# A change to a kernel

A Trainium2 kernel in raw Bass. Each change is traced through the code before it is run; then its result is given, and at the end why.

## The inputs

From the reference program:

~~~python
D_MODEL = 1024
BATCH = 1
SEQ = 128
DEPTH = 1
DEC_BATCH = 1
DEC_SEQ = 512
PAST_LEN = 128
GRID_W = 64
SSD_EXPAND = 2
SSD_D_INNER = SSD_EXPAND * D_MODEL
SSD_HEADDIM = 64
SSD_HEADS = SSD_D_INNER // SSD_HEADDIM
SSD_GROUPS = 8
D_STATE = 128
CONV_W = 5
CHUNK = 128
XBC_DIM = SSD_D_INNER + 2 * SSD_GROUPS * D_STATE
N_HEADS = 16
N_KV_HEADS = 4
HEAD_DIM = D_MODEL // N_HEADS
Q_BLOCK = 128
ROPE_THETA = 10000.0
N_KEYS = 128
N_EXPERTS = N_KEYS * N_KEYS
PEER_HEADS = 8
PEER_TOPK = 16
PEER_DQ = 256
TOK_BLOCK = 128
EPS = 1e-6
IN_SIZES = (SSD_D_INNER, XBC_DIM, SSD_HEADS, SSD_HEADS, N_HEADS * HEAD_DIM,
            N_KV_HEADS * HEAD_DIM, N_KV_HEADS * HEAD_DIM, D_MODEL, D_MODEL)
IN_DIM = SSD_D_INNER + XBC_DIM + 2 * SSD_HEADS + N_HEADS * HEAD_DIM + 2 * N_KV_HEADS * HEAD_DIM + 2 * D_MODEL
kernel_name = "hybrid_ssd_gqa_peer_diffusion_step"
~~~

The reference program's inputs, by name, type and shape:

~~~text
x_prompt: float32 [1, 128, 1024]
x_sample: float32 [1, 512, 1024]
cache_k: float32 [1, 1, 128, 4, 64]
cache_v: float32 [1, 1, 128, 4, 64]
state_ssm_fwd: float32 [1, 1, 32, 64, 128]
state_ssm_bwd: float32 [1, 1, 32, 64, 128]
c: float32 [1, 1024]
c_ctx: float32 [1024]
w_ada: float32 [1, 1024, 6144]
b_ada: float32 [1, 6144]
norm1_w: float32 [1, 1024]
norm2_w: float32 [1, 1024]
w_in: float32 [1, 1024, 9792]
conv_w: float32 [1, 5, 4096]
conv_b: float32 [1, 4096]
a_log_f: float32 [1, 32]
a_log_b: float32 [1, 32]
dt_bias_f: float32 [1, 32]
dt_bias_b: float32 [1, 32]
d_skip: float32 [1, 32]
ssd_norm_w: float32 [1, 2048]
w_ssd_out: float32 [1, 2048, 1024]
q_norm_w: float32 [1, 64]
k_norm_w: float32 [1, 64]
w_attn_out: float32 [1, 1024, 1024]
w_o: float32 [1, 1024, 1024]
w_pq: float32 [1, 1024, 2048]
peer_keys: float32 [1, 8, 2, 128, 128]
peer_u: float32 [1, 16384, 1024]
peer_v: float32 [1, 16384, 1024]
final_norm_w: float32 [1024]
~~~

## The kernel

This version passes the check below. Parts that the changes do not touch are left out, as marked.

~~~python
from contextlib import ExitStack
import concourse.bass as bass
from concourse import mybir
F32 = mybir.dt.float32
F32R = mybir.dt.float32r
U32 = mybir.dt.uint32
ALU = mybir.AluOpType
ACT = mybir.ActivationFunctionType
AX = mybir.AxisListType
P = 128
D = 1024
KD = D // P
T = 640
NT = T // P
TH = T // 2
EPS = 1e-6
UC = 256
HEADS, HP, NS, GROUPS = 32, 64, 128, 8
HPG = HEADS // GROUPS
DI = HEADS * HP
NH, NKV, HD = 16, 4, 64
# ... lines 22 to 25 left out
TS = NTS * P
TD = T - TS
# ... lines 28 to 56 left out
        self.nc, self.K = nc, K
    def load(self, sp, n, slot):
        K = self.K
# ... lines 60 to 64 left out
        K = self.K
# ... lines 66 to 70 left out
        K = self.K
# ... lines 72 to 81 left out
def phase_modulate(nc, K, ctx):
    S = Stream(nc, K)
    sem = K.phase_semaphores(ctx)
    sb = lambda n, s, d=F32: ctx.enter_context(nc.sbuf_tensor(n, s, d))
# ... lines 86 to 93 left out
    ssq = sb("ssq", [P, NT])
# ... lines 95 to 105 left out
    sq_done = sem("m_sq"); ms_done = sem("m_ms"); rt_done = sem("m_rt"); rstd_done = sem("m_rstd")
# ... lines 107 to 237 left out
def phase_tokens(nc, K, ctx):
    S = Stream(nc, K)
    sem = K.phase_semaphores(ctx)
    sb = lambda n, s, d=F32: ctx.enter_context(nc.sbuf_tensor(n, s, d))
    PAIRS = N_TOK // 2
    QH, KH = 8, NKV
    PARTS = (3, 4, 2, 5)
    ps = [ctx.enter_context(nc.psum_tensor(f"t_ps{t}", [P, 2 * UC], F32)) for t in range(NT)]
# ... lines 246 to 259 left out
    ss = [sb(f"q_ss{i}", [P, QH]) for i in range(2)]
# ... lines 261 to 287 left out
    with nc.Block() as block:
        @block.sync
        def _(sp):
# ... lines 291 to 326 left out
            for j in range(4):
                for i in range(2):
                    sp.dma_start(K.gates[0:2, i * D + j * UC:i * D + (j + 1) * UC], b_row[32 * j:32 * j + 2, i * UC:(i + 1) * UC]).then_inc(g_out, 16)
# ... lines 330 to 344 left out
        def _(act):
            def square(i, t):
                act.wait_ge(mm_done, NT * i + t + 1)
                n = (QH if i < 2 else KH) * HD
                nc.scalar.activation(sq[t % 2][:, 0:n], ps[t][:, 0:n], ACT.Square).then_inc(sq_done, 1)
                if i == 2:
                    nc.scalar.activation(K.vals[:, t, :], ps[t][:, n:2 * UC], ACT.Copy).then_inc(v_done, 1)
            def root(i, t):
                c = NT * i + t
                act.wait_ge(ms_done, c + 1)
                n = QH if i < 2 else KH
                nc.scalar.activation(ss[c % 2][:, 0:n], ss[c % 2][:, 0:n], ACT.Sqrt).then_inc(rt_done, 1)
            def evacuate(g):
                n = turn[g]
                act.wait_ge(tr_done, n + 1)
# ... lines 360 to 365 left out
                nc.scalar.activation(out, ps_t[n % 2][:, :, :], ACT.Copy).then_inc(tr_ev, 1)
# ... lines 367 to 376 left out
            for i in range(PAIRS):
# ... lines 378 to 389 left out
                if i == 0:
                    act.wait_ge(ada_used, 2)
                    nc.scalar.activation(row[:, :], ps_row[:, :], ACT.Copy).then_inc(row_ev, 1)
# ... lines 393 to 403 left out
        def _(dve):
# ... lines 405 to 410 left out
            def normed(i, t):
# ... lines 412 to 415 left out
                dve.wait_ge(sq_done, c + 1)
                link(nc.vector.tensor_reduce(s, heads(sq[t % 2][:, 0:n * HD]), axis=AX.X, op=ALU.add))
                nc.vector.tensor_scalar(s, s, 1.0 / HD, EPS, ALU.mult, ALU.add).then_inc(ms_done, 1)
                dve.wait_ge(rt_done, c + 1)
# ... lines 420 to 425 left out
                if turn[g] >= 3 and g >= 4:
                    dve.wait_ge(tr_done, turn[g - 3] + 1)
# ... lines 428 to 483 left out
            for i in range(PAIRS):
# ... lines 485 to 488 left out
                if i == 0:
                    dve.wait_ge(small, 32)
                    dve.wait_ge(tr_done, turn[COLS] + 1)
                    for b in range(2):
                        nc.vector.tensor_tensor(modc[:, 8 * b:8 * b + 8, :].rearrange("p (j h) c -> p j h c", h=2),
                                                ps_t[turn[COLS] % 2][:, 2 * b:2 * b + 2, :].rearrange("p h (j x) -> p j h x", j=4)[:, :, :, 0:2],
                                                b_col[:, 24 + 8 * b:32 + 8 * b].rearrange("p (j h) -> p j h", h=2).unsqueeze(3).to_broadcast([P, 4, 2, 2]),
                                                ALU.add).then_inc(modc_done, 1)
                    dve.wait_ge(modc_done, 2)
                    nc.vector.tensor_copy(K.add2[:, :, :], modc[:, 0:8, :]).then_inc(scale_done, 1)
                    nc.vector.tensor_scalar(K.mul2[:, :, :], modc[:, 8:16, :], 1.0, None, ALU.add).then_inc(scale_done, 1)
# ... lines 500 to 506 left out
            nc.vector.tensor_tensor(b_row[:, :], ps_row[:, :], b_row[:, :], ALU.add).then_inc(grow_done, 1)
        @block.tensor
        def _(pe):
# ... lines 510 to 517 left out
            def transposes(g):
# ... lines 519 to 533 left out
                mm.then_inc(tr_done, 1)
# ... lines 535 to 579 left out
def phase_attention(nc, K, ctx):
    S = Stream(nc, K)
    sem = K.phase_semaphores(ctx)
    sb = lambda n, s, d=F32: ctx.enter_context(nc.sbuf_tensor(n, s, d))
    SCALE = float(HD) ** -0.5
    STEPS = [(h, qt) for h in range(NH) for qt in range(NT)]
# ... lines 586 to 612 left out
    with nc.Block() as block:
        @block.sync
        def _(sp):
# ... lines 616 to 622 left out
            for s in range(2):
                sp.wait_ge(xc_out[s], 16 * GROUPS // 2)
# ... lines 625 to 687 left out
        def _(dve):
            dve.wait_ge(par_in, 32)
            def normalise(j):
                dve.wait_ge(exp_done, j + 1)
                nc.vector.reciprocal(rc[:, j:j + 1], sm[:, j:j + 1]).then_inc(rc_done, 1)
                dve.wait_ge(rc_done, j + 1)
                nc.vector.tensor_scalar(probs(j), probs(j), rc[:, j:j + 1], None, ALU.mult).then_inc(pn_done, 1)
            def output(h):
# ... lines 696 to 698 left out
                nc.vector.tensor_copy(K.QT[rows, h // 2, P:T], ps_o[rows, 1, 0:4 * P]).then_inc(oev, 1)
            def convolve(i):
# ... lines 701 to 704 left out
                if w == 0:
# ... lines 706 to 708 left out
                    nc.vector.tensor_scalar(out, taps[:, 0:WC], cw[:, tile, 0:1], cb[:, tile:tile + 1], ALU.mult, ALU.add).then_inc(cv, 1)
                else:
                    dve.wait_ge(cv, 4 * m + w)
                    nc.vector.scalar_tensor_tensor(out, taps[:, w:w + WC], cw[:, tile, w:w + 1], out, ALU.mult,
                                                   ALU.add).then_inc(cv if w < CW - 1 else conv_done, 1)
# ... lines 714 to 730 left out
        def _(act):
            act.wait_ge(zero, 1)
            def evacuate(j):
# ... lines 734 to 738 left out
                nc.scalar.activation(PT[h % 2][:, 0:n, qt * P:(qt + 1) * P], ps_t[:, 0:n, :], ACT.Copy).then_inc(ptev, 1)
            def conv_input(m):
# ... lines 741 to 747 left out
                nc.scalar.activation(cin[:, m % 2, 2 * PAD + TH:2 * PAD + T], ps_p[:, 1, 0:TH], ACT.Copy).then_inc(cin_done, 1)
            def silu(g):
                act.wait_ge(conv_done, 4 * g + 4)
                nc.scalar.activation(xc[g % 2][:, :, :], xc[g % 2][:, :, :], ACT.Silu).then_inc(silu_done, 1)
            for j in range(J + 2):
                if j < J:
# ... lines 754 to 756 left out
                    nc.scalar.activation(probs(j), scores(j), ACT.Exp, bias=nb[:, j:j + 1], scale=SCALE,
                                         accum_out=sm[:, j:j + 1]).then_inc(exp_done, 1)
# ... lines 759 to 768 left out
def phase_attn_out(nc, K, ctx):
    S = Stream(nc, K)
    sem = K.phase_semaphores(ctx)
    sb = lambda n, s, d=F32: ctx.enter_context(nc.sbuf_tensor(n, s, d))
    oT = [sb(f"g_oT{i}", [P, KD, T], F32R) for i in range(2)]
    yb = [sb(f"g_yb{i}", [P, 4, TH]) for i in range(2)]
    ps = [[ctx.enter_context(nc.psum_tensor(f"g_ps{s}{i}", [P, TH], F32)) for i in range(4)] for s in range(2)]
    oh_done = sem("g_oh"); ol_done = sem("g_ol"); mm_done = sem("g_mm"); ev_done = sem("g_ev")
    out_done = [sem("g_out0"), sem("g_out1")]
    with nc.Block() as block:
        @block.sync
        def _(sp):
            for i in range(N_AT):
                S.load(sp, U_AT + i + 3, (i + 1) % 2)
                sp.wait_ge(ev_done, 4 * (i + 1))
                sp.dma_start(K.yb_dram[2 * i:2 * i + 2].rearrange("m p t -> p m t"),
                             yb[i % 2][:, :, :].rearrange("p (m a) t -> p m (a t)", a=2)).then_inc(out_done[i % 2], 16)
# ... lines 786 to 807 left out
        def _(act):
            for q in range(4):
                nc.scalar.activation(oT[0][:, 2 * q:2 * q + 2, :], K.QT[:, 2 * q:2 * q + 2, :], ACT.Copy).then_inc(oh_done, 1)
            for i in range(N_AT):
# ... lines 812 to 814 left out
                for b in range(4):
                    nc.scalar.activation(yb[i % 2][:, b, :], ps[i % 2][b][:, :], ACT.Copy).then_inc(ev_done, 1)
# ... lines 817 to 825 left out
def phase_ssd(nc, K, ctx):
    S = Stream(nc, K)
    sem = K.phase_semaphores(ctx)
    sb = lambda n, s, d=F32: ctx.enter_context(nc.sbuf_tensor(n, s, d))
    pb = lambda n, s: ctx.enter_context(nc.psum_tensor(n, s, F32))
    XW = HPG * HP
    STEPS = GROUPS * NT
    ORDER = [4, 3, 2, 1, 0]
    SLOTQ = STEPS + NT + 1
# ... lines 835 to 837 left out
    xb = [sb(f"s_xb{i}", [P, NT, XW + NS]) for i in range(2)]
    xs = [sb(f"s_xs{i}", [P, 2, XW]) for i in range(2)]
    st = sb("s_st", [P, NT, 2, XW])
    pv = [sb(f"s_pv{i}", [P, 4, 2, XW]) for i in range(2)]
    rT = [sb(f"s_rT{i}", [P, 2, HPG, P]) for i in range(2)]
    E = sb("s_E", [P, HPG, P])
    stl = sb("s_stl", [P, P]); stu = sb("s_stu", [P, P])
# ... lines 845 to 853 stand in the diff
    ps_tr, ps_sc = ps_trs[:, 0:XW + NS], ps_trs[:, XW + NS:XW + 2 * NS]
    par_in = sem("s_par"); xx_in = [sem("s_xx_in0"), sem("s_xx_in1")]; bc_in = [sem(f"s_bc_in{i}") for i in range(3)]
    tr_mm, xb_done, xs_done, st_mm, st_done = sem("s_tr"), sem("s_xb_done"), sem("s_xs_done"), sem("s_stmm"), sem("s_st_done")
    pv_in = [sem("s_pv_in0"), sem("s_pv_in1")]
    pv_done, pv_step, s_out = sem("s_pv_done"), sem("s_pv_step"), sem("s_s_out")
    rT_done, T_mm, sc_mm, E_done, ml_done = sem("s_rT_done"), sem("s_T"), sem("s_sc"), sem("s_E_done"), sem("s_ml")
# ... lines 860 to 866 stand in the diff
        return ap.unsqueeze(len(ap.shape)).to_broadcast(list(ap.shape) + [n])
    def decay(row, c, g):
# ... lines 869 to 875 stand in the diff
        return [u for u, i in pieces_of(q) if i == (NT - 1 if u % 2 == 0 else 3)]
    def split_point(items):
        return (len(items) + 1) // 2
    def ssd_steps(q):
        a = q if q < STEPS else None
        b = q - NT if NT <= q < NT + STEPS else None
        f = q - NT - 1 if NT + 1 <= q < NT + 1 + STEPS else None
        return a, b, f
    with nc.Block() as block:
        @block.sync
        def _(sp):
# ... lines 887 to 899 left out
            def store_states(g):
                sp.wait_ge(st_done, NT * g + NT)
                sp.dma_start(K.out_new_sf[:, 4 * g:4 * g + HPG, :], heads(st[:, 0, 0, :])).then_inc(s_out, 16)
# ... lines 903 to 914 stand in the diff
                    sp.dma_start(K.gate_dram[m], gst[m % 2][:, :, :].rearrange("p a t -> p (a t)")).then_inc(g_out[m % 2], 16)
            load_group(0)
            load_states(0)
            load_group(1)
            S.load(sp, U_ZG + 3, 1)
            for q in range(SLOTQ + 1):
                if q % NT == 0 and 1 <= q // NT and q // NT + 1 < GROUPS:
                    load_group(q // NT + 1)
                if q % NT == 0 and 1 <= q // NT < GROUPS:
                    load_states(q // NT)
                if q % NT == 1 and 1 <= q // NT <= GROUPS:
                    store_states(q // NT - 1)
                if q >= 1:
                    for u, i in pieces_of(q - 1):
                        store_piece(u, i)
                    f = ssd_steps(q - 1)[2]
                    if f is not None:
                        store_y(f)
                    for u in last_pieces(q - 1):
                        if u + 4 <= N_ZG + 2:
                            S.load(sp, U_ZG + u + 4, u % 2)
            sp.wait_ge(s_out, GROUPS * 32)
# ... lines 937 to 943 stand in the diff
            def build_rT(b):
                g, c = b // NT, b % NT
                if b >= 2:
# ... lines 947 to 952 left out
            def carry(g, n):
# ... lines 954 to 964 left out
                nc.gpsimd.tensor_tensor(v[:, to - 1, d, :], v[:, to - 1, d, :], st[:, c, d, :], ALU.add).then_inc(pv_done, 1)
            def skip(b):
                g, c = b // NT, b % NT
# ... lines 968 to 974 stand in the diff
                g, c = b // NT, b % NT
                pool.wait_ge(ml_done, b + 1)
# ... lines 977 to 980 left out
            for q in range(SLOTQ):
                a, b, f = ssd_steps(q)
                if q >= NT - 1 and q - NT + 1 < STEPS:
                    build_rT(q - NT + 1)
                if b is not None:
                    skip(b)
                g, k = (q - 2) // NT, (q - 2) % NT
                if 0 <= g < GROUPS:
# ... lines 989 to 991 left out
                if b is not None:
                    forward_part(b)
        @block.tensor
        def _(pe):
            def transposes(a):
# ... lines 997 to 1004 left out
                for m in range(3):
                    src = xx[g % 2][:, m, :] if m < 2 else bc[g % 3][:, 0, :]
                    mm = nc.tensor.transpose(ps_tr[:, m * P:(m + 1) * P], src[:, c0(c):c0(c) + P], K.ident[:, :])
                mm.then_inc(tr_mm, 1)
            def states(a):
# ... lines 1010 to 1013 left out
                nc.tensor.matmul(ps_st[:, :, :], xb[g % 2][:, c, XW:], xs[a % 2][:, :, :], start=True, stop=True).then_inc(st_mm, 1)
            def between(b):
# ... lines 1016 to 1018 left out
                pe.wait_ge(xb_done, min(b + NT, STEPS))
# ... lines 1020 to 1026 left out
            def outputs(f):
                g, c = f // NT, f % NT
                if f:
                    pe.wait_ge(y_done, f)
# ... lines 1031 to 1040 left out
            def piece(u, i):
# ... lines 1042 to 1045 left out
                if s == 0:
                    n, tc = u // 2 * NT + i, slice(i * P, (i + 1) * P)
                    if n:
                        pe.wait_ge(z_copied, n)
# ... lines 1050 to 1052 left out
                    mm.then_inc(z_mm, 1)
# ... lines 1054 to 1067 left out
            for q in range(SLOTQ):
                a, b, f = ssd_steps(q)
                todo = pieces_of(q)
# ... lines 1071 to 1074 left out
                if b is not None:
                    between(b)
                for u, i in todo[:split_point(todo)]:
                    piece(u, i)
                if a is not None:
                    transposes(a)
                for u, i in todo[split_point(todo):]:
                    piece(u, i)
        @block.scalar
        def _(act):
            def token_major(a):
# ... lines 1086 to 1090 left out
                nc.scalar.activation(xb[g % 2][:, c, :], ps_tr, ACT.Copy).then_inc(xb_done, 1)
            def chunk_states(a):
# ... lines 1093 to 1100 left out
                nc.scalar.activation(st[:, ORDER[k]], ps_st[:, :, :], ACT.Copy).then_inc(st_done, 1)
# ... lines 1102 to 1104 left out
                    act.wait_ge(M_done, b)
                nc.scalar.activation(E[:, :, :], ps_T[:, :, :], ACT.Exp).then_inc(E_done, 1)
            def evacuate(u, i):
# ... lines 1108 to 1120 stand in the diff
                    if n >= 2:
                        act.wait_ge(g_out[n % 2], 16 * (n // 2))
# ... lines 1123 to 1131 stand in the diff
                    exps(b)
                for u, i in todo[:split_point(todo)]:
                    evacuate(u, i)
                if a is not None:
                    token_major(a)
                for u, i in todo[split_point(todo):]:
# ... lines 1138 to 1141 left out
        def _(dve):
            def weighted(a):
# ... lines 1144 to 1147 left out
                for d, row in ((0, 1), (1, 4)):
                    ins = nc.vector.tensor_tensor(heads(xs[a % 2][:, d, :]), heads(xb[g % 2][:, c, 0:XW]), per_head(decay(row, c, g), HP),
# ... lines 1150 to 1157 left out
            def mix(b):
# ... lines 1159 to 1165 left out
                nc.vector.tensor_tensor(B[:, :, :], B[:, :, :], A[:, :, :], ALU.add).then_inc(PM, 1)
# ... lines 1167 to 1169 left out
                    dve.wait_ge(y_mm, b - 1)
                nc.vector.tensor_tensor(M[b % 2][:, :, :], B[:, :, :], E[:, :, :], ALU.mult).then_inc(M_done, 1)
            def finish(f):
# ... lines 1173 to 1181 stand in the diff
                                            ps_so[:, :, :].rearrange("p a (h d) -> p a h d", h=HPG),
                                            per_head(K.decay[:, 0:4:3, at:at + HPG], HP), ALU.mult).then_inc(t3_done, 1)
                    nc.vector.tensor_tensor(y[:, :], ps_y[:, 0:XW], xd[f % 2][:, :], ALU.add).then_inc(y_step, 1)
                    dve.wait_ge(t3_done, 4 * g + c)
                    dve.wait_ge(y_step, 8 * g + (2 * c - 1))
                    nc.vector.tensor_tensor(y[:, :], y[:, :], t3[:, 0, :], ALU.add).then_inc(y_step, 1)
                    dve.wait_ge(y_step, 8 * g + 2 * c)
                    nc.vector.tensor_tensor(y[:, :], y[:, :], t3[:, 1, :], ALU.add).then_inc(y_done, 1)
# ... lines 1190 to 1195 stand in the diff
                    finish(f)
                if b is not None:
                    masks(b)
                    mix(b)
                if a is not None:
                    weighted(a)
                for u in last_pieces(q - 1):
                    S.lo(dve, U_ZG + u + 2, u % 2)
# ... lines 1204 to 1225 stand in the diff
        def _(dve):
# ... lines 1227 to 1273 stand in the diff
    sem = K.phase_semaphores(ctx)
    sb = lambda n, s, d=F32: ctx.enter_context(nc.sbuf_tensor(n, s, d))
    ga = [sb(f"o_ga{i}", [P, 2, T]) for i in range(2)]
    gb = [sb(f"o_gb{i}", [P, 2, T]) for i in range(2)]
    mb = [sb(f"o_mb{i}", [P, 2, T]) for i in range(2)]
    ps = [[ctx.enter_context(nc.psum_tensor(f"o_ps{s}{i}", [P, TH], F32)) for i in range(4)] for s in range(2)]
    ld = [sem("o_ld0"), sem("o_ld1")]
    mm_done = sem("o_mm"); sig_done = sem("o_sig"); other = sem("o_other"); added = sem("o_added")
    with nc.Block() as block:
        @block.sync
        def _(sp):
            def block_dmas(c, s):
                sp.dma_start(ga[s][:, :, :], K.gate_dram[2 * c:2 * c + 2].rearrange("m p t -> p m t")).then_inc(ld[s], 16)
                sp.dma_start(gb[s][:, :, :], K.gate_dram[KD + 2 * c:KD + 2 * c + 2].rearrange("m p t -> p m t")).then_inc(ld[s], 16)
                sp.dma_start(mb[s][:, :, :], K.yb_dram[2 * c:2 * c + 2].rearrange("m p t -> p m t")).then_inc(ld[s], 16)
# ... lines 1289 to 1297 left out
        def _(pe):
            pe.sem_inc(K.so_free, 8)
            def unit(c, s, half):
                S.ready(pe, 2 * c + (U_SO + half))
                wh, wl = (x[half][:, :].rearrange("p (k c) -> p k c", k=KD) for x in (K.whi, K.wlo))
                for m in range(2):
                    for k in range(KD):
                        cols, kk = slice(m * P, (m + 1) * P), half * KD + k
                        for lhs, rhs, f, l in ((wh, K.yT[0], kk == 0, False), (wh, K.yT[1], False, False),
                                               (wl, K.yT[0], False, kk == 2 * KD - 1)):
# ... lines 1308 to 1329 left out
        def _(dve):
            for c in range(4):
# ... lines 1332 to 1338 left out
                for b in range(4):
                    v = ga[s][:, b // 2, (b % 2) * TH:(b % 2 + 1) * TH]
                    nc.vector.tensor_tensor(v, v, ps[s][b][:, :], ALU.mult).then_inc(K.so_free, 1)
                dve.wait_ge(K.so_free, 4 * c + 12)
                dve.wait_ge(other, c + 1)
                nc.vector.tensor_tensor(K.merged[:, 2 * c:2 * c + 2, :], mb[s][:, :, :], ga[s][:, :, :], ALU.add).then_inc(added, 1)
                S.lo(dve, 2 * c + (U_SO + 3), 1)
def phase_mix_out(nc, K, ctx):
    S = Stream(nc, K)
    sem = K.phase_semaphores(ctx)
    sb = lambda n, s, d=F32: ctx.enter_context(nc.sbuf_tensor(n, s, d))
# ... lines 1350 to 1353 left out
    ps = [ctx.enter_context(nc.psum_tensor(f"x_ps{t}", [P, 2 * UC], F32)) for t in range(NT)]
    ps_x = [ctx.enter_context(nc.psum_tensor(f"x_px{i}", [P, 4, P], F32)) for i in range(3)]
    x_in = sem("x_x_in"); mh = sem("x_mh"); ml = sem("x_ml"); mm_done = sem("x_mm")
    scaled = sem("x_scaled"); res = sem("x_res"); sq_done = sem("x_sq"); ms_done = sem("x_ms"); rt_done = sem("x_rt")
    r_done = sem("x_r"); xn_done = sem("x_xn"); tr_done = sem("x_tr"); hf_done = sem("x_hf_done"); hh = sem("x_hh"); hl = sem("x_hl")
    x_out = sem("x_out")
    half = lambda t, h: 2 * t + h
    with nc.Block() as block:
        @block.sync
        def _(sp):
            sp.dma_start(x[:, :, :], K.x.rearrange("(t p) d -> p t d", p=P)).then_inc(x_in, 16)
            for g in range(2):
                sp.dma_start(g1[:, g, :], K.gates[g:g + 1, 0:D].partition_broadcast(P).rearrange("p o d -> p (o d)")).then_inc(x_in, 16)
            for n in range(U_O, U_PQ):
                S.load(sp, n + 3, (n + 3) % 2)
            for t in range(NT):
                sp.wait_ge(res, NT + t + 1)
                sp.dma_start(K.x2_dram[t * P:(t + 1) * P, :], x[:, t, :]).then_inc(x_out, 16)
                sp.wait_ge(x_out, 16 * (t + 1))
        @block.tensor
        def _(pe):
            def transposes(t):
                pe.wait_ge(xn_done, t + 1)
                for h in range(2):
# ... lines 1378 to 1382 left out
                    mm.then_inc(tr_done, 1)
# ... lines 1384 to 1402 left out
        def _(act):
            def squares(t):
                act.wait_ge(res, NT + t + 1)
                if t >= 2:
                    act.wait_ge(tr_done, 2 * (t - 1))
                nc.scalar.activation(xn[t % 2][:, :], x[:, t, :], ACT.Square, accum_out=ss[:, t:t + 1]).then_inc(sq_done, 1)
            def root(t):
                act.wait_ge(ms_done, t + 1)
                nc.scalar.activation(ss[:, t:t + 1], ss[:, t:t + 1], ACT.Sqrt).then_inc(rt_done, 1)
            def modulated(t):
                for h in range(2):
                    n = half(t, h)
                    act.wait_ge(tr_done, n + 1)
# ... lines 1416 to 1422 left out
            for t in range(NT):
                tc = slice(t * P, (t + 1) * P)
                nc.scalar.activation(mT[0][:, :, tc], K.merged[:, :, tc], ACT.Copy).then_inc(mh, 1)
# ... lines 1426 to 1436 left out
        def _(dve):
            def residual(i, t):
# ... lines 1439 to 1443 left out
                nc.vector.tensor_tensor(tmp[:, :], ps[t][:, :], g1[:, group(t), cols], ALU.mult).then_inc(scaled, 1)
                dve.wait_ge(scaled, n + 1)
                nc.vector.tensor_tensor(x[:, t, cols], x[:, t, cols], tmp[:, :], ALU.add).then_inc(res, 1)
            def normed(t):
                dve.wait_ge(sq_done, t + 1)
                nc.vector.tensor_scalar(ss[:, t:t + 1], ss[:, t:t + 1], 1.0 / D, EPS, ALU.mult, ALU.add).then_inc(ms_done, 1)
                dve.wait_ge(rt_done, t + 1)
                nc.vector.reciprocal(ss[:, t:t + 1], ss[:, t:t + 1]).then_inc(r_done, 1)
                dve.wait_ge(r_done, t + 1)
                if t >= 2:
                    dve.wait_ge(tr_done, 2 * (t - 1))
                nc.vector.tensor_scalar(xn[t % 2][:, :], x[:, t, :], ss[:, t:t + 1], None, ALU.mult).then_inc(xn_done, 1)
# ... lines 1456 to 1483 left out
def phase_route(nc, K, ctx):
    S = Stream(nc, K)
    sem = K.phase_semaphores(ctx)
    sb = lambda n, s, d=F32: ctx.enter_context(nc.sbuf_tensor(n, s, d))
# ... lines 1488 to 1502 left out
    BLOCKS = [(0, 1, 3, 8), (24, 4, 4, 4), (40, 8, 8, 1), (48, 0, 1, 16)]
    ps = [ctx.enter_context(nc.psum_tensor(f"r_ps{i}", [P, TS if i % 2 == 0 else TD], F32)) for i in range(4)]
# ... lines 1505 to 1508 left out
    tr_done = sem("r_tr"); ev_done = sem("r_ev")
    with nc.Block() as block:
# ... lines 1511 to 1517 left out
        def _(pe):
# ... lines 1519 to 1550 left out
            for t in range(NTD):
# ... lines 1552 to 1555 left out
                mm.then_inc(tr_done, 1)
        @block.scalar
        def _(act):
            def copies(h, s):
# ... lines 1560 to 1563 left out
                for m in range(2):
                    for a in range(2):
                        nc.scalar.activation(q[s][:, m, PART[a]], ps[2 * m + a][:, :], ACT.Copy).then_inc(q_done, 1)
                S.hi(act, h + (U_PQ + 2), s)
            def score_copies(h, s):
# ... lines 1569 to 1571 left out
                for b in range(3):
                    n = 2 if b < 2 else 1
                    nc.scalar.activation(sc[s][:, 2 * b:2 * b + n, :, :], ps_k[b][:, 0:n, :, :], ACT.Copy).then_inc(sc_done, 1)
# ... lines 1575 to 1590 left out
            for t in range(NTD):
                act.wait_ge(tr_done, t + 1)
                nc.scalar.activation(K.slotsT[:, :, t * P:(t + 1) * P], ps_t[:, :, :], ACT.Copy).then_inc(ev_done, 1)
        @block.vector
        def _(dve):
# ... lines 1596 to 1654 left out
            nc.vector.scalar_tensor_tensor(K.sidx[:, :, :], slots[:, 0, 0:NTS, :], float(NKEYS), slots[:, 1, 0:NTS, :], ALU.mult, ALU.add).then_inc(chain, 1)
            nc.vector.tensor_copy(K.sgate[:, :, :], slots[:, 2, 0:NTS, :]).then_inc(chain, 1)
def phase_gates(nc, K, ctx):
    sem = K.phase_semaphores(ctx)
    sb = lambda n, s, d=F32: ctx.enter_context(nc.sbuf_tensor(n, s, d))
    TB, Q, HOT = 64, 8, 3
    STEPS, BLOCKS = TB // Q, TD // TB
# ... lines 1662 to 1665 left out
    ps = [[ctx.enter_context(nc.psum_tensor(f"e_ps{u}{i}", [P, Q // 2, P], F32)) for i in range(2)] for u in range(2)]
# ... lines 1667 to 1672 left out
    with nc.Block() as block:
        @block.sync
        def _(sp):
            for b in range(BLOCKS):
                sp.wait_ge(ev_done, 2 * STEPS * (b + 1))
# ... lines 1678 to 1720 left out
        def _(act):
            nc.scalar.activation(identr[:, :], K.ident[:, :], ACT.Copy).then_inc(id_done, 1)
            for g in range(ALL):
# ... lines 1724 to 1726 left out
                for h in range(2):
                    act.wait_ge(mm_done, 2 * g + h + 1)
                    at = Q * i + Q // 2 * h
                    nc.scalar.activation(stage[b % 2][:, :, at:at + Q // 2].rearrange("p i t -> p t i"),
                                         ps[g % 2][h][:, :, :], ACT.Copy).then_inc(ev_done, 1)
            for t in range(NTS):
                act.wait_ge(row_mm, t + 1)
                for i in range(2):
                    nc.scalar.activation(K.hrow[:, t, i * 512:(i + 1) * 512].rearrange("p (k c) -> p k c", k=4), ps_h[i][:, :, :], ACT.Copy).then_inc(row_done, 1)
def phase_experts(nc, K, ctx):
    sem = K.phase_semaphores(ctx)
    sb = lambda n, s, d=F32: ctx.enter_context(nc.sbuf_tensor(n, s, d))
    PAIRS = NKEYS // 2
    TB = 64
# ... lines 1741 to 1759 left out
    scaled = sem("p_scaled"); summed = sem("p_summed"); sq_done = sem("p_sq_done"); ms_done = sem("p_ms"); rt_done = sem("p_rt")
    r_done = sem("p_r"); o_done = sem("p_o"); out = sem("p_out")
    with nc.Block() as block:
        @block.sync
        def _(sp):
# ... lines 1765 to 1778 left out
            for g in range(2):
                sp.dma_start(gate2[:, g, :], K.gates[g:g + 1, D:2 * D].partition_broadcast(P).rearrange("p o d -> p (o d)")).then_inc(row_in, 16)
# ... lines 1781 to 1790 left out
            sp.dma_start(res, K.x2_dram.rearrange("(t p) d -> p t d", p=P)).then_inc(res_in, 16)
# ... lines 1792 to 1843 left out
        def _(act):
            def split_hi(unit, slot):
                act.wait_ge(K.w_loaded[slot], (unit - slot + 2) * 8)
                nc.scalar.activation(K.whi[slot][:, :], K.raw[slot][:, :], ACT.Copy).then_inc(K.w_hi_done, 1)
# ... lines 1848 to 1853 left out
            def w_hi(n, s):
# ... lines 1855 to 1857 left out
                nc.scalar.activation(Wh[s][:, :, :], W[:, :, :], ACT.Copy).then_inc(wh_done, 1)
# ... lines 1859 to 1890 left out
            for t in range(NT + 1):
                if t < NT:
                    act.wait_ge(summed, t + 1)
                    if t:
                        act.wait_ge(sq_done, t)
                    nc.scalar.activation(sq, res[:, t, :], ACT.Square, accum_out=ss[:, t:t + 1]).then_inc(sq_done, 1)
                if t:
                    act.wait_ge(ms_done, t)
                    nc.scalar.activation(ss[:, t - 1:t], ss[:, t - 1:t], ACT.Sqrt).then_inc(rt_done, 1)
        @block.vector
        def _(dve):
# ... lines 1902 to 1930 left out
            def take(n, s, j, t):
# ... lines 1932 to 1934 left out
                nc.vector.scalar_tensor_tensor(ys[:, t, :], uv[:, b, D:2 * D], sw[:, b:b + 1], ys[:, t, :], ALU.mult, ALU.add).then_inc(v_done, 1)
# ... lines 1936 to 1959 left out
            def residual(t):
# ... lines 1961 to 1967 left out
                nc.vector.tensor_tensor(res[:, t, :], res[:, t, :], fin[:, t, :], ALU.add).then_inc(summed, 1)
            def mean_square(t):
                dve.wait_ge(sq_done, t + 1)
                nc.vector.tensor_scalar(ss[:, t:t + 1], ss[:, t:t + 1], 1.0 / D, EPS, ALU.mult, ALU.add).then_inc(ms_done, 1)
            def norm(t):
                dve.wait_ge(rt_done, t + 1)
                nc.vector.reciprocal(ss[:, t:t + 1], ss[:, t:t + 1]).then_inc(r_done, 1)
                dve.wait_ge(r_done, t + 1)
                nc.vector.scalar_tensor_tensor(res[:, t, :], res[:, t, :], ss[:, t:t + 1], norm_w[:, :], ALU.mult, ALU.mult).then_inc(o_done, 1)
# ... lines 1977 to 1989 left out
    K.sems = []
    def phase_semaphores(ctx):
        def sem(name):
            K.sems.append(ctx.enter_context(nc.semaphore(name)))
            return K.sems[-1]
# ... lines 1995 to 1997 left out
    K.phase_semaphores, K.pool_dma = phase_semaphores, pool_dma
# ... lines 1999 to 2005 left out
def build(nc, K):
    ctx = ExitStack()
    with ctx:
        sb = lambda n, s, d=F32: ctx.enter_context(nc.sbuf_tensor(n, s, d))
        sem = lambda n: ctx.enter_context(nc.semaphore(n))
        K.raw = [sb(f"w_raw{i}", [P, 8 * UC]) for i in range(2)]
        K.whi = [sb(f"w_hi{i}", [P, 8 * UC], F32R) for i in range(2)]
        K.wlo = [sb(f"w_lo{i}", [P, 8 * UC], F32R) for i in range(2)]
        K.w_loaded = [sem("w_loaded0"), sem("w_loaded1")]
        K.pool_dma_sems = [sem(f"pool_dma{i}") for i in range(NT + 7)]
        K.w_hi_done, K.w_lo_done, K.hilo_free = (sem(n) for n in ("w_hi_done", "w_lo_done", "hilo_free"))
        K.ident, K.ones, K.iota = sb("ident", [P, P]), sb("ones", [P, P]), sb("iota", [P, P])
# ... lines 2018 to 2023 stand in the diff
            K.hT = [h_ctx.enter_context(nc.sbuf_tensor(f"hT{i}", [P, KD, T], F32R)) for i in range(2)]
            with ExitStack() as o:
                K.QT = o.enter_context(nc.sbuf_tensor("QT", [P, KD, T], F32))
                with ExitStack() as kv:
                    K.KT = kv.enter_context(nc.sbuf_tensor("KT", [P, NKV, T + PAST], F32))
# ... lines 2029 to 2033 left out
        K.so_free = sem("so_free")
        K.merged = sb("merged", [P, KD, T])
        with ExitStack() as yc:
            K.yT = [yc.enter_context(nc.sbuf_tensor(f"yT{i}", [P, DI // P, T], F32R)) for i in range(2)]
            for phase in (phase_ssd_norm, phase_ssd_out):
                run_phase(nc, K, phase)
        K.h2D = [sb(f"h2D{i}", [P, KD, TD], F32R) for i in range(2)]
        flat = K.merged[:, :, :].rearrange("p k t -> p (k t)")
        K.hrow, K.ysum = (flat[:, i * NTS * D:(i + 1) * NTS * D].rearrange("p (t d) -> p t d", t=NTS) for i in range(2))
        K.sidx, K.sgate = (flat[:, 4 * D + i * NTS * SLOTS:4 * D + (i + 1) * NTS * SLOTS].bitcast(d).rearrange("p (t s) -> p t s", t=NTS)
                           for i, d in enumerate((U32, F32)))
        K.gathered = [sem(f"gathered{b}") for b in range(RING)]
# ... lines 2046 to 2052 left out
def pack_units(w, cols=UC):
    k = w.shape[0] // P
    return w.reshape(k, P, w.shape[1] // cols, cols).transpose(2, 1, 0, 3).reshape(-1, P, k * cols)
def kernel(**inputs):
# ... lines 2057 to 2061 left out
    w_in = a["w_in"][0]
# ... lines 2063 to 2066 left out
    ssd = np.stack([pack_units(xs), pack_units(np.stack([bc.reshape(D, 8, P), cc.reshape(D, 8, P)], 2).reshape(D, 2048))], 1).reshape(16, P, 2048)
# ... lines 2068 to 2070 left out
    v = a["peer_v"][0].reshape(64, 2, P, D).transpose(0, 2, 1, 3).reshape(64, P, 2048)
# ... lines 2072 to 2077 left out
    arrays = {
# ... lines 2079 to 2094 left out
        "final_norm_w": a["final_norm_w"].reshape(1, D),
        "uv_rows": np.concatenate([a["peer_u"][0], a["peer_v"][0]], 1),
    }
    arrays = {k: np.ascontiguousarray(v) for k, v in arrays.items()}
    nc = bacc.Bacc("TRN2", target_bir_lowering=False, num_devices=1)
    K = Shared()
# ... lines 2101 to 2107 stand in the diff
    for name, shape in scratch.items():
        setattr(K, name, nc.dram_tensor(name, shape, F32, kind="Internal").ap())
    build(nc, K)
# ... lines 2111 to 2113 left out
    return (y[0:P].reshape(1, P, D), y[P:].reshape(1, 512, D), r["out_new_k"].reshape(1, 1, P, NKV, HD),
            r["out_new_v"].reshape(1, 1, P, NKV, HD), state(r["out_new_sf"]), state(r["out_new_sb"]))
~~~

## The check

Each version is built for the chip and then run in the instruction-level simulator with its race detector on. The run must end, and the outputs must be finite and agree with the reference within bounds. A version can fail by a data race, a semaphore race, a deadlock, NaN or inf, wrong values, a read of memory that it has not written, or a refusal by the build. The simulator fills memory that was never written with NaN and refuses most reads of bytes that still belong to an earlier tile.

## Change 1, to the kernel above

~~~diff
--- before.py
+++ after.py
@@ -845,9 +845,9 @@
     A = sb("s_A", [P, HPG, P]); B = sb("s_B", [P, HPG, P])
     M = [sb(f"s_M{i}", [P, HPG, P]) for i in range(2)]
     t3 = sb("s_t3", [P, 2, XW]); xd = [sb(f"s_xd{i}", [P, XW]) for i in range(2)]
-    yb = [sb(f"s_yb{i}", [P, XW]) for i in range(2)]
+    yb = sb("s_yb", [P, XW])
     dsk = sb("s_dsk", [P, HEADS])
-    zst = sb("s_zst", [P, NT, UC]); gst = [sb(f"s_gst{i}", [P, 2, TH]) for i in range(2)]
+    zst = [sb(f"s_zst{i}", [P, NT, UC]) for i in range(2)]; gst = [sb(f"s_gst{i}", [P, 2, TH]) for i in range(2)]
     ps_trs = pb("s_ptr", [P, XW + 2 * NS]); ps_T = pb("s_pT", [P, HPG, P]); ps_so = pb("s_pso", [P, 2, XW])
     ps_st = pb("s_pst", [P, 2, XW]); ps_y = pb("s_py", [P, XW])
     ps_z = pb("s_pz", [P, UC]); ps_g = pb("s_pg", [P, 2, 512])
@@ -860,7 +860,7 @@
     A_done, B_done, PM, M_done = sem("s_A_done"), sem("s_B_done"), sem("s_PM"), sem("s_M_done")
     y_mm, xd_done, t3_done, y_step, y_done = sem("s_y"), sem("s_xd_done"), sem("s_t3_done"), sem("s_y_step"), sem("s_y_done")
     y_out = [sem("s_y_out0"), sem("s_y_out1")]
-    z_mm, z_copied, z_silu, z_out = sem("s_zmm"), sem("s_zcp"), sem("s_zsilu"), sem("s_zout")
+    z_mm, z_copied, z_silu, gz_done, sq_done = sem("s_zmm"), sem("s_zcp"), sem("s_zsilu"), sem("s_gz"), sem("s_sq_done")
     g_mm, g_copied, g_out = sem("s_gmm"), sem("s_gcp"), [sem("s_gout0"), sem("s_gout1")]
     heads = lambda ap: ap.rearrange("p (h d) -> p h d", d=HP)
     def per_head(ap, n):
@@ -869,7 +869,7 @@
         return K.decay[:, row, 4 * g + c * HEADS:4 * g + c * HEADS + HPG]
     PIECES = [(u, i) for u in range(N_ZG) for i in range(NT if u % 2 == 0 else 4)]
     def pieces_by(q):
-        return 0 if q < 0 else min(len(PIECES), (q + 1) * len(PIECES) // (STEPS + NT))
+        return 0 if q < 0 else min(len(PIECES), (q + 1) * len(PIECES) // (STEPS + 2))
     def pieces_of(q):
         return PIECES[pieces_by(q - 1):pieces_by(q)]
     def last_pieces(q):
@@ -903,12 +903,9 @@
                 sp.dma_start(K.out_new_sb[:, 4 * g:4 * g + HPG, :], heads(st[:, 0, 1, :])).then_inc(s_out, 16)
             def store_y(f):
                 g, c = f // NT, f % NT
-                sp.wait_ge(y_done, f + 1)
-                sp.dma_start(K.y_dram[c * P:(c + 1) * P, g * XW:(g + 1) * XW], yb[f % 2][:, :]).then_inc(y_out[f % 2], 16)
+                sp.wait_ge(gz_done, f + 1)
+                sp.dma_start(K.y_dram[c * P:(c + 1) * P, g * XW:(g + 1) * XW], zst[g % 2][:, c, :]).then_inc(y_out[f % 2], 16)
             def store_piece(u, i):
-                if u % 2 == 0 and i == NT - 1:
-                    sp.wait_ge(z_silu, u // 2 + 1)
-                    sp.dma_start(K.z_dram[:, u // 2 * UC:(u // 2 + 1) * UC].rearrange("(t p) c -> p t c", p=P), zst[:, :, :]).then_inc(z_out, 16)
                 if u % 2 and i % 2:
                     m = u // 2 * 2 + i // 2
                     sp.wait_ge(g_copied, m + 1)
@@ -937,7 +934,6 @@
             for s in range(2):
                 sp.wait_ge(y_out[s], STEPS // 2 * 16)
                 sp.wait_ge(g_out[s], GROUPS * 16)
-            sp.wait_ge(z_out, GROUPS * 16)
         @block.gpsimd
         def _(pool):
             pool.wait_ge(par_in, 16)
@@ -968,7 +964,7 @@
                 if c == 0:
                     pool.wait_ge(xb_done, NT * g + NT)
                 if b >= 2:
-                    pool.wait_ge(y_done, b - 1)
+                    pool.wait_ge(sq_done, b - 1)
                 nc.gpsimd.tensor_tensor(heads(xd[b % 2][:, :]), heads(xb[g % 2][:, c, 0:XW]), per_head(dsk[:, 4 * g:4 * g + HPG], HP),
                                         ALU.mult).then_inc(xd_done, 1)
             def forward_part(b):
@@ -1108,13 +1104,16 @@
                 if u % 2 == 0:
                     n = u // 2 * NT + i
                     act.wait_ge(z_mm, n + 1)
-                    if i == 0 and u:
-                        act.wait_ge(z_out, 16 * (u // 2))
-                    nc.scalar.activation(zst[:, i, :], ps_z[:, :], ACT.Copy).then_inc(z_copied, 1)
+                    z = zst[u // 2 % 2]
+                    if u >= 4:
+                        f = n - 2 * NT
+                        act.wait_ge(sq_done, f + 1)
+                        act.wait_ge(y_out[f % 2], 16 * (f // 2 + 1))
+                    nc.scalar.activation(z[:, i, :], ps_z[:, :], ACT.Copy).then_inc(z_copied, 1)
                     if i == NT - 1:
                         act.sem_inc(K.hilo_free, 1)
                         act.wait_ge(z_copied, n + 1)
-                        nc.scalar.activation(zst[:, :, :], zst[:, :, :], ACT.Silu).then_inc(z_silu, 1)
+                        nc.scalar.activation(z[:, :, :], z[:, :, :], ACT.Silu).then_inc(z_silu, 1)
                 elif i % 2:
                     n = u // 2 * 2 + i // 2
                     act.wait_ge(g_mm, n + 1)
@@ -1123,9 +1122,15 @@
                     nc.scalar.activation(gst[n % 2][:, :, :], ps_g[:, :, 0:TH], ACT.Copy).then_inc(g_copied, 1)
                     if i == 3:
                         act.sem_inc(K.hilo_free, 1)
-            for q in range(SLOTQ):
+            def squares(f):
+                g, c = f // NT, f % NT
+                act.wait_ge(gz_done, f + 1)
+                nc.scalar.activation(xd[f % 2][:, :], zst[g % 2][:, c, :], ACT.Square, accum_out=K.ssq[:, c, g:g + 1]).then_inc(sq_done, 1)
+            for q in range(SLOTQ + 1):
                 a, b, f = ssd_steps(q)
-                todo = pieces_of(q)
+                todo = pieces_of(q) if q < SLOTQ else []
+                if ssd_steps(q - 1)[2] is not None:
+                    squares(ssd_steps(q - 1)[2])
                 if 1 <= q <= STEPS:
                     chunk_states(q - 1)
                 if b is not None:
@@ -1173,9 +1178,9 @@
                 g, c = f // NT, f % NT
                 dve.wait_ge(y_mm, f + 1)
                 dve.wait_ge(xd_done, f + 1)
-                if f >= 2:
-                    dve.wait_ge(y_out[f % 2], 16 * (f // 2))
-                y = yb[f % 2]
+                if f:
+                    dve.wait_ge(gz_done, f)
+                y = yb
                 if c:
                     at = 4 * g + c * HEADS
                     nc.vector.tensor_tensor(t3[:, :, :].rearrange("p a (h d) -> p a h d", h=HPG),
@@ -1190,6 +1195,8 @@
                 else:
                     nc.vector.tensor_tensor(y[:, :], ps_y[:, 0:XW], xd[f % 2][:, :], ALU.add).then_inc(y_done, 1)
                 dve.wait_ge(y_done, f + 1)
+                dve.wait_ge(z_silu, g + 1)
+                nc.vector.tensor_tensor(zst[g % 2][:, c, :], y[:, :], zst[g % 2][:, c, :], ALU.mult).then_inc(gz_done, 1)
             for q in range(SLOTQ + 1):
                 a, b, f = ssd_steps(q)
                 if f is not None:
@@ -1204,22 +1211,19 @@
 def phase_ssd_norm(nc, K, ctx):
     sem = K.phase_semaphores(ctx)
     sb = lambda n, s, d=F32: ctx.enter_context(nc.sbuf_tensor(n, s, d))
-    KI = DI // P
-    y = [sb(f"n_y{i}", [P, DI]) for i in range(2)]
-    z = [sb(f"n_z{i}", [P, DI]) for i in range(2)]
+    y = [sb(f"n_y{i}", [P, DI]) for i in range(3)]
     w = sb("n_w", [P, DI]); ss = sb("n_ss", [P, NT])
-    ps = [ctx.enter_context(nc.psum_tensor(f"n_ps{i}", [P, 4, P], F32)) for i in range(4)]
-    y_in = [sem(f"n_y_in{i}") for i in range(2)]
-    w_in = sem("n_w_in"); gz_done = sem("n_gz"); sq_done = sem("n_sq"); ms_done = sem("n_ms"); rt_done = sem("n_rt")
+    ps = [[ctx.enter_context(nc.psum_tensor(f"n_ps{s}{i}", [P, 4, P], F32)) for i in range(4)] for s in range(2)]
+    y_in = [sem(f"n_y_in{i}") for i in range(3)]
+    w_in = sem("n_w_in"); ss_done = sem("n_ss_done"); ms_done = sem("n_ms"); rt_done = sem("n_rt")
     r_done = sem("n_r"); yn_done = sem("n_yn"); tr_done = sem("n_tr"); hi_done = sem("n_hi"); lo_done = sem("n_lo")
     with nc.Block() as block:
         @block.sync
         def _(sp):
             for t in range(NT):
-                if t >= 2:
-                    sp.wait_ge(tr_done, 4 * (t - 1))
-                sp.dma_start(y[t % 2][:, :], K.y_dram[t * P:(t + 1) * P, :]).then_inc(y_in[t % 2], 16)
-                sp.dma_start(z[t % 2][:, :], K.z_dram[t * P:(t + 1) * P, :]).then_inc(y_in[t % 2], 16)
+                if t >= 3:
+                    sp.wait_ge(tr_done, 4 * (t - 2))
+                sp.dma_start(y[t % 3][:, :], K.y_dram[t * P:(t + 1) * P, :]).then_inc(y_in[t % 3], 16)
                 if t == 0:
                     sp.dma_start(w[:, :], K.ssd_norm_w.partition_broadcast(P).rearrange("p o d -> p (o d)")).then_inc(w_in, 16)
         @block.vector
@@ -1227,47 +1231,40 @@
             def lows(t):
                 for b in range(4):
                     dve.wait_ge(hi_done, 4 * t + b + 1)
-                    nc.vector.tensor_tensor(K.yT[1][:, 4 * b:4 * b + 4, t * P:(t + 1) * P], ps[b][:, :, :],
+                    nc.vector.tensor_tensor(K.yT[1][:, 4 * b:4 * b + 4, t * P:(t + 1) * P], ps[t % 2][b][:, :, :],
                                             K.yT[0][:, 4 * b:4 * b + 4, t * P:(t + 1) * P].bitcast(F32), ALU.subtract).then_inc(lo_done, 1)
-            for t in range(NT):
-                s = t % 2
-                dve.wait_ge(y_in[s], 32 * (t // 2 + 1))
-                nc.vector.tensor_tensor(y[s][:, :], y[s][:, :], z[s][:, :], ALU.mult).then_inc(gz_done, 1)
-                dve.wait_ge(sq_done, t + 1)
-                nc.vector.tensor_scalar(ss[:, t:t + 1], ss[:, t:t + 1], 1.0 / DI, EPS, ALU.mult, ALU.add).then_inc(ms_done, 1)
+            nc.vector.tensor_reduce(ss[:, :], K.ssq[:, :, :], axis=AX.X, op=ALU.add).then_inc(ss_done, 1)
+            dve.wait_ge(ss_done, 1)
+            nc.vector.tensor_scalar(ss[:, :], ss[:, :], 1.0 / DI, EPS, ALU.mult, ALU.add).then_inc(ms_done, 1)
+            dve.wait_ge(rt_done, 1)
+            nc.vector.reciprocal(ss[:, :], ss[:, :]).then_inc(r_done, 1)
+            dve.wait_ge(r_done, 1)
+            dve.wait_ge(w_in, 16)
+            for t in range(NT + 1):
+                if t < NT:
+                    s = t % 3
+                    dve.wait_ge(y_in[s], 16 * (t // 3 + 1))
+                    nc.vector.scalar_tensor_tensor(y[s][:, :], y[s][:, :], ss[:, t:t + 1], w[:, :], ALU.mult, ALU.mult).then_inc(yn_done, 1)
                 if t:
                     lows(t - 1)
-                dve.wait_ge(rt_done, t + 1)
-                nc.vector.reciprocal(ss[:, t:t + 1], ss[:, t:t + 1]).then_inc(r_done, 1)
-                dve.wait_ge(r_done, t + 1)
-                if t == 0:
-                    dve.wait_ge(w_in, 16)
-                nc.vector.scalar_tensor_tensor(y[s][:, :], y[s][:, :], ss[:, t:t + 1], w[:, :], ALU.mult, ALU.mult).then_inc(yn_done, 1)
-            lows(NT - 1)
         @block.scalar
         def _(act):
-            def highs(t):
+            act.wait_ge(ms_done, 1)
+            nc.scalar.activation(ss[:, :], ss[:, :], ACT.Sqrt).then_inc(rt_done, 1)
+            for t in range(NT):
                 for b in range(4):
                     act.wait_ge(tr_done, 4 * t + b + 1)
-                    nc.scalar.activation(K.yT[0][:, 4 * b:4 * b + 4, t * P:(t + 1) * P], ps[b][:, :, :], ACT.Copy).then_inc(hi_done, 1)
-            for t in range(NT):
-                act.wait_ge(gz_done, t + 1)
-                nc.scalar.activation(z[t % 2][:, :], y[t % 2][:, :], ACT.Square, accum_out=ss[:, t:t + 1]).then_inc(sq_done, 1)
-                act.wait_ge(ms_done, t + 1)
-                nc.scalar.activation(ss[:, t:t + 1], ss[:, t:t + 1], ACT.Sqrt).then_inc(rt_done, 1)
-                if t:
-                    highs(t - 1)
-            highs(NT - 1)
+                    nc.scalar.activation(K.yT[0][:, 4 * b:4 * b + 4, t * P:(t + 1) * P], ps[t % 2][b][:, :, :], ACT.Copy).then_inc(hi_done, 1)
         @block.tensor
         def _(pe):
             for t in range(NT):
                 pe.wait_ge(yn_done, t + 1)
                 for b in range(4):
-                    if t:
-                        pe.wait_ge(lo_done, 4 * (t - 1) + b + 1)
+                    if t >= 2:
+                        pe.wait_ge(lo_done, 4 * (t - 2) + b + 1)
                     for i in range(4):
                         k = 4 * b + i
-                        mm = nc.tensor.transpose(ps[b][:, i, :], y[t % 2][:, k * P:(k + 1) * P], K.ident[:, :])
+                        mm = nc.tensor.transpose(ps[t % 2][b][:, i, :], y[t % 3][:, k * P:(k + 1) * P], K.ident[:, :])
                     mm.then_inc(tr_done, 1)
 def phase_ssd_out(nc, K, ctx):
     S = Stream(nc, K)
@@ -2018,6 +2015,7 @@
         K.tri_le, K.tri_gt, K.tri_ge, K.tri_lt = (sb(n, [P, P]) for n in ("tri_le", "tri_gt", "tri_ge", "tri_lt"))
         K.mul1, K.add1, K.mul2, K.add2 = (sb(n, [P, KD, 2]) for n in ("mul1", "add1", "mul2", "add2"))
         K.silu_c = sb("silu_c", [P, KD, 2])
+        K.ssq = sb("ssd_ssq", [P, NT, GROUPS])
         K.dt, K.dtA = sb("dt", [P, NT, 64]), sb("dtA", [P, NT, 64])
         K.decay = sb("decay", [P, 6, NT * HEADS])
         with ExitStack() as h_ctx:
@@ -2101,7 +2099,7 @@
     for name, v in arrays.items():
         setattr(K, name, nc.dram_tensor("in_" + name, v.shape, F32, kind="ExternalInput").ap())
     outs = {"y": (T, D), "new_k": (P, 256), "new_v": (P, 256), "new_sf": (P, HEADS, HP), "new_sb": (P, HEADS, HP)}
-    scratch = {"gates": (2, 2 * D), "z_dram": (T, DI), "gate_dram": (2 * KD, P, T), "yb_dram": (KD, P, T), "y_dram": (T, DI), "x2_dram": (T, D),
+    scratch = {"gates": (2, 2 * D), "gate_dram": (2 * KD, P, T), "yb_dram": (KD, P, T), "y_dram": (T, DI), "x2_dram": (T, D),
                "g_dram": (TD // 64, P, P, 64), "xc_dram": (GROUPS, P, 4 * WC)}
     for name, shape in outs.items():
         setattr(K, "out_" + name, nc.dram_tensor("out_" + name, shape, F32, kind="ExternalOutput").ap())
~~~

### Trace

1. Hunks in order.
   - `yb` becomes one buffer; `zst` becomes two.
   - Semaphores `z_out` and others give way to `gz_done`, `sq_done`.
   - `pieces_by` divides by `STEPS + 2`.
   - `store_y` sends `zst[g % 2][:, c, :]` after `gz_done`; the `z_dram` store and its final wait go.
   - `skip` waits on `sq_done`.
   - `evacuate` gains waits on `sq_done` and `y_out`; `squares` is new and runs in a loop of `SLOTQ + 1` trips.
   - `finish` drops its `y_out` wait, waits on `gz_done`, `z_silu`, and multiplies into `zst`.
   - `phase_ssd_norm` uses three `y`, eight PSUM tiles and `K.ssq`.
   - `K.ssq` is allocated; `z_dram` goes from the scratch list.

2. Space. `zst` grows by 5*256*4 = 5120 bytes per partition, `yb` shrinks by 256*4 = 1024, `K.ssq` adds 5*8*4 = 160. The total for the phase cannot be formed from the printed lines. The norm phase drops from four 8 KiB tiles to three. Its PSUM is eight tiles of 4*128*4 = 2048 bytes, exactly the eight banks of the Trainium skill's PSUM page. No overflow shows.

3. Schedule. `store_piece` stores 2 blocks per odd unit and `g_out` ends at `GROUPS * 16` on each of two semaphores, so there are 8 odd units and 8 even ones: 8*5 + 8*4 = 72 pieces, STEPS = 40, SLOTQ = 46. `pieces_by(q)` is (q+1)*72//42. Does the silu of group g come in time for `finish(5g)` at q = 5g+6? It needs 9g+5 pieces: g = 0 gives q = 2 against 6; g = 7 gives 68 pieces, q = 39 against 41. ACT issues it before DVE needs it.

4. Could ACT wait on its own later `squares`? Piece (2g, i) waits for `sq_done` f+1 with f = 5g+i-10, and `squares(f)` opens ACT trip f+7. For g = 2, i = 0: piece at q = 11, squares(0) at 7. For g = 7, i = 4: piece at q = 39, squares(29) at 36. Earlier on the same queue in each case. The matching `store_y(f)` stands in SP trip f+7, behind pieces of trip f+6 at most, so SP does not need the blocked piece either. No cycle from these lines.

5. `xd`. `squares(f)` overwrites `xd[f % 2]` after `gz_done` f+1, and `finish(f)` has read it by `y_done` f+1, which precedes that multiply. Pool refills it in `skip(f+2)` after `sq_done` ≥ f+1. For b = 2, skip is in trip 7, waiting for squares(0) in ACT trip 7, which waits for DVE trip 6. That closes.

6. Single `yb`. `finish(f)` waits `gz_done` ≥ f before its first write, so the multiply of f-1 has read it. The multiply waits for `y_done` ≥ f+1 and `z_silu` ≥ g+1, and XW = 4*64 = 256 = UC, so shapes agree. This is SBUF-only DVE work, legal.

7. `zst` reuse. Slot g % 2 column i is read last by the store of f = n-10 and by squares(f). ACT guards with
   `act.wait_ge(y_out[f % 2], 16 * (f // 2 + 1))`.
   For f = 0 that is y_out[0] ≥ 16, for f = 2 it is 32, for f = 29 it is y_out[1] ≥ 240. Is each value reachable only by the store meant? `y_out[0]` is raised by stores 0, 2, 4, and so on. Formerly `finish(f)` held back with `dve.wait_ge(y_out[f % 2], 16 * (f // 2))` before `y_done`, so store f was issued only after store f-2 had landed. That line is removed.

8. What now holds store 2 behind the landing of store 0? SP issues `store_y(2)` in trip 9 after `gz_done` ≥ 3. `gz_done` 3 needs finish(2), which waits on `gz_done` 2, `y_mm`, `xd_done`, `z_silu` 1. `xd_done` 3 needs `sq_done` ≥ 1, a read by ACT, not the DMA. None of these is a store's completion. The first ACT wait on `y_out` is piece (4, 0) in trip 11; SP trip 9 waits for `g_copied` of pieces no later than trip 8. So stores 0 and 2, and store 4 in SP trip 11 (pieces of trip 10), can all be issued before ACT passes y_out[0] ≥ 16.

9. Could being on one queue order them? The Trainium skill's DMA page says completion is not FIFO per issuing engine, that 16 engines finish independently, and that two DMAs in flight sharing one semaphore let a wait for 16·(k+1) pass on increments of the later one. So y_out[0] ≥ 16 may be met by parts of stores 0 and 2, while store 0 still reads `zst[0][:, 0, :]` and ACT overwrites it.

10. Late trip: f = 25 is awaited at piece (14, 0), ACT trip 37, while store 27 stands in SP trip 34 and store 29 in SP trip 36. Outside that, `finish(27)` depends on the silu of group 5, whose evacuations awaited stores 15 to 19 only. The overlap persists through the phase; several stores per parity may be open. The final drain to `STEPS // 2 * 16` is the full total, so it is unambiguous; only the new intermediate waits suffer.

11. Compare `g_out[n % 2]`: ACT waits for 16*(n//2) before refilling `gst[n % 2]`, and SP stores only after `g_copied`, so there a store follows its predecessor's landing. The per-parity pair of `y_out` relied on that same shape, now lost since the buffer turns over every ten chunks.

12. Norm phase. `K.ssq` is written at column (c, g) for all 40 f, ACT trip 46 holding squares(39). `y[t % 3]` is reloaded for t = 3 after `tr_done` ≥ 4, which follows DVE's wait on `y_in[0]` ≥ 16; the next increment is ordered. PSUM set t % 2 is refilled after `lo_done` ≥ 4(t-2)+b+1. ss goes through reduce, scale, Sqrt, reciprocal, each with a wait. PE reading y after `yn_done`; the reload waits for all four groups of transposes of that tile. Nothing fails here.

13. Weighing. Control flow and data flow look complete, and no deadlock appears. The ambiguous `y_out` waits in `evacuate` exist by structure on any schedule: increments of store f+2 are not ordered after the wait aimed at store f. A data race on `zst` is its consequence. The expected first report is the semaphore race.

Verdict before the run: it fails with a semaphore race (chance of passing: 14 in 100).

### Result

The version failed with a semaphore race.

~~~text
SemaphoreRace: Activation (I-10612) waits for semaphore $245 s_y_out0 >= 16, which can be met by SP (I-6973) (incremented it to 16) and also by SP (I-6997) (incremented it to 48): on hardware the wait may pass after either.
~~~

## Trying a fix

Steps 7 to 9 found this fault. I-10612 is the ACT wait for `s_y_out0 >= 16`; the increments to 16 and 48 fit SP's stores 0 and 4. `store_y` must order each store behind its predecessor of the same parity, without taking more semaphores.

~~~diff
--- before.py
+++ after.py
@@ -905,4 +905,6 @@
                 g, c = f // NT, f % NT
                 sp.wait_ge(gz_done, f + 1)
+                if f >= 2:
+                    sp.wait_ge(y_out[f % 2], 16 * (f // 2))
                 sp.dma_start(K.y_dram[c * P:(c + 1) * P, g * XW:(g + 1) * XW], zst[g % 2][:, c, :]).then_inc(y_out[f % 2], 16)
             def store_piece(u, i):
~~~

Store f+2 now follows the landing of store f, so its increments come after those that the ACT wait counts, and the SP wait itself sees no later increment. SP waits only for DMAs that it has already issued, so no cycle arises. The final total stays 20 stores of 16 per semaphore. No memory or semaphore is added. What remains is a second fault, hidden so far, likely in the left-out lines or the norm phase. Chance of passing: 88 in 100.

The patched version passed the check.

The pass confirms that ordering same-parity stores removes the reported race; no second fault showed. The patched version was not run on a chip. The patch cures the fault and gives up overlap between stores of one parity, and SP's later loads and stores queue behind the new wait. "`store_y` must order" is too strong: the wait could stand in `finish`, where the old one was.

## Why change 1 failed

By the Trainium skill's DMA page, a wait on a semaphore shared by DMAs in flight can pass on the later one's increments. An increment that the wait did not count is safe when it is ordered after the wait or after the increments counted. The removed `finish` wait gave the second order. A chip is exposed too: that page reports such an early pass on trn2, and ACT could then overwrite a `zst` column still being read.

The trace in hindsight. Steps 7 to 9 decided it, and they hold. Step 8 already included store 4. Step 1 is wrong, without effect, that `z_out` "and others" give way to `gz_done` and `sq_done`: in the printed diff of `phase_ssd` only `z_out` goes. One count in step 2 is off without effect: with `w`, the norm phase goes from five 8 KiB tiles to four, not from four to three. Step 8 rests partly on left-out lines behind `y_mm` and `xd_done`; the message confirms its conclusion. Step 2 could form no total; the patched version, which leaves the buffers alone, built and passed, so space suffices. Its pass also supports steps 4, 5, 6 and 12 in the simulator.

To carry over. When a change removes a wait on a DMA completion semaphore, check whether it was also what kept later DMAs on that semaphore from being issued before earlier ones landed; if so, every intermediate wait on it can become ambiguous.
